# A change to a kernel

A Trainium2 kernel in raw Bass for eight cores. Each change is traced through the code before it is run; then its result is given, and at the end why.

## The inputs

From the reference program:

~~~python
D_MODEL = 1024
BATCH = 1
SEQ = 512
DEPTH = 1
CHUNK = 64
Q_BLOCK = 128
D_MIX = D_MODEL
DIFF_HEADS = 4
DIFF_QK_DIM = 64
DIFF_V_DIM = 2 * DIFF_QK_DIM
DIFF_WIDTH = DIFF_HEADS * DIFF_V_DIM
MLA_HEADS = 4
MLA_Q_RANK = 256
MLA_KV_RANK = 128
MLA_NOPE_DIM = 128
MLA_ROPE_DIM = 64
MLA_QK_DIM = MLA_NOPE_DIM + MLA_ROPE_DIM
MLA_V_DIM = 128
MLA_WIDTH = MLA_HEADS * MLA_V_DIM
ROPE_THETA = 10000.0
REL_BUCKETS = 32
REL_MAX_DIST = 128
RMS_EPS = 1e-6
NEG_INF = -1e30
COL_DIFF_Q = DIFF_HEADS * 2 * DIFF_QK_DIM
COL_DIFF_K = DIFF_HEADS * 2 * DIFF_QK_DIM
COL_DIFF_V = DIFF_WIDTH
COL_MLA_CQ = MLA_Q_RANK
COL_MLA_CKV = MLA_KV_RANK
COL_MLA_KR = MLA_ROPE_DIM
COL_GATE = D_MIX
IN_COLS = COL_DIFF_Q + COL_DIFF_K + COL_DIFF_V + COL_MLA_CQ + COL_MLA_CKV + COL_MLA_KR + COL_GATE
ML_HEADS = 4
ML_HEAD_DIM = 256
ML_W = ML_HEADS * ML_HEAD_DIM
ML_CHUNK = 64
SC_W = D_MODEL
CONV_K = 3
SB_HEADS = 16
SB_HEAD_DIM = 64
SB_W = SB_HEADS * SB_HEAD_DIM
SB_BLOCK = 128
N_BRANCH = 3
def setup_inputs(seed=0):
    out = dict(first_inputs(seed))
    for name, value in second_inputs(seed + 1).items():
        if name != "x":
            out[name + "_2"] = value
    return out
def setup_inputs(seed=0):
    import zlib
    import numpy as np
    out = dict(_drawn_inputs(seed))
    spreads = {}
    factors = {'ada_b': 3.335,
     'diff_q_norm': 8.0,
     'diff_k_norm': 6.876,
     'diff_lambda': 4.624,
     'diff_sub_norm': 2.951,
     'mla_q_a_norm': 8.0,
     'mla_kv_a_norm': 7.912,
     'mla_q_norm': 8.0,
     'mla_k_norm': 8.0,
     'ml_norm_g_2': 18.099,
     'norm_mlp_g_2': 9.589,
     'norm_final_g_2': 23.374}
    for name, (base, spread) in spreads.items():
        noise = np.random.default_rng([zlib.crc32(name.encode()), seed]).standard_normal(out[name].shape)
        drawn = base * np.exp(spread * noise) if base else spread * noise
        out[name] = __import__('jax').numpy.asarray(drawn.astype(out[name].dtype))
    for name, factor in factors.items():
        out[name] = (out[name] * factor).astype(out[name].dtype)
    return out
~~~

## The kernel

This version passes the check below. Parts that the changes do not touch are left out, as marked.

~~~python
import math
from contextlib import ExitStack
import numpy as np
import concourse.bass as bass
from concourse import mybir
F32 = mybir.dt.float32
F32R = mybir.dt.float32r
BF16 = mybir.dt.bfloat16
I32 = mybir.dt.int32
ALU = mybir.AluOpType
ACT = mybir.ActivationFunctionType
AX = mybir.AxisListType.X
P = 128
SEQ = 512
D = 1024
TT = SEQ // P
KT = D // P
HK = 4
CH = 512
N_CORES = 8
OWN = SEQ // N_CORES
# ... lines 22 to 25 left out
SPLIT = 2
# ... lines 27 to 38 left out
MLH, MLD = 4, 256
# ... lines 40 to 54 left out
def shape_constants():
# ... lines 56 to 59 left out
    for j, (_, b) in enumerate(STEPS):
# ... lines 61 to 65 left out
    heads = np.arange(MLH)
    four = np.concatenate([np.eye(MLH), heads[:, None] % 2 == np.arange(2), heads[:, None] // 2 == np.arange(2)], 1)
# ... lines 68 to 72 left out
def core_constants(core):
    at = np.arange(SEQ)
# ... lines 75 to 80 left out
    return {
        "k_mask": mask.reshape(P, 2 * TT * OWN),
        "k_rows": np.broadcast_to(rows.reshape(1, 2 * SEQ), (MLH, 2 * SEQ)),
# ... lines 84 to 88 left out
class Line:
    def __init__(self, eng, sem):
        self.eng, self.sem, self.n = eng, sem, 0
    def mark(self, ins):
        ins.then_inc(self.sem, 1)
        self.n += 1
        return self.n
    def settle(self):
        self.eng.wait_ge(self.sem, self.n)
    def then(self, ins):
        self.mark(ins)
        self.settle()
def chunk_plan(A):
# ... lines 102 to 116 left out
    h, freed = 0, {"act": 0, "dve": 0}
    for c in plan:
        c["first"], h = h, h + c["halves"]
        c["end"] = h
        freed[c["reader"]] += 1
        c["free_at"] = freed[c["reader"]]
# ... lines 123 to 130 left out
def group_plan(A):
# ... lines 132 to 138 left out
    groups += [wide("gsc", w2, GATE_COL + D), wide("gml", w2, GATE_COL), wide("gsb", w2, GATE_COL + 2 * D),
               wide("psc", A["w_sc_proj"], 0), wide("mlv", w2, ML_COL + 2 * D), wide("pml", A["w_ml_proj"], 0),
# ... lines 141 to 144 left out
def build(nc, A, ctx):
    top = [(nc.sbuf_base + 31) // 32 * 32]
    def at(name, shape, dt=F32, offset=None):
        size = (int(np.prod(shape[1:])) * (2 if dt == BF16 else 4) + 31) // 32 * 32
        if offset is None:
            offset = top[0]
            top[0] += size
        assert offset + size <= nc.sbuf_usable_end, (name, offset, size)
        return nc.alloc_sbuf_tensor_at(name, shape, dt, offset=offset)
# ... lines 154 to 163 left out
    w_hi_at = top[0]
    w_hi = [at(f"w_hi{i}", [P, HK, CH], F32R) for i in range(SPLIT)]
    w_lo = [at(f"w_lo{i}", [P, HK, CH], F32R) for i in range(SPLIT)]
# ... lines 167 to 178 left out
    rstd_x = at("rstd_x", [P, TT])
# ... lines 180 to 182 left out
    gate_b = at("gate_b", [1, D], F32, w_hi_at)
# ... lines 184 to 187 left out
    S1 = top[0]
# ... lines 189 to 192 left out
    r = Region(S1)
# ... lines 194 to 232 left out
    bias_first = at("bias_first", [P, 4, SEQ], F32, w_hi_at + 8192 * SPLIT)
# ... lines 234 to 247 left out
    r = Region(S1)
    Hh, Hl = r("h_hi", [P, KT, SEQ], F32R), r("h_lo", [P, KT, SEQ], F32R)
# ... lines 250 to 255 left out
    gf, gx, gF, gM = (r(n, [MLH, SEQ]) for n in ("gf", "gx", "gF", "gM"))
    rows = Region(rows_at)
    gates = [rows(f"sig_{n}", [P, CH]) for n in ("sc", "ml", "sb")]
    conv_at = rows.o
    sc_c, sc_zT = rows("sc_c", [P, CH]), rows("sc_zT", [P, CH])
    assert rows.o <= r.o
    sc_halo = at("sc_halo", [P, GRP * HALO // P], F32, conv_at)
    conv_a, conv_b = (at(f"conv_{n}", [P, KT, OWN], F32, conv_at + 2048 * i) for i, n in enumerate("ab"))
    gf_at = Region(rows_at + 4 * SEQ)
    m_diag, em, em2 = gf_at("m_diag", [MLH, MLH * OWN]), gf_at("em", [MLH, OWN]), gf_at("em2", [MLH, 2 * OWN])
# ... lines 266 to 270 left out
    assert r.o >= conv_at + 2 * 8192
# ... lines 272 to 280 left out
    gcol = r("gcol", [P, TT * MLH])
    den = r("den", [P, 8])
    qt_at = r.o
    qth, qtl = r("qt_hi", [P, KT, MLH * OWN], F32R), r("qt_lo", [P, KT, MLH * OWN], F32R)
    vrow = at("vrow", [MLH, 2, SEQ], F32, rows_at - 8 * SEQ)
    r1 = Region(qt_at)
    r1.o += 4 * D
    gate_row, otmp = r1("gate_row", [P, D]), r1("otmp", [P, 2, CH])
    diag = r1("diag", [P, TT, P])
    sq2 = at("sq2", [P, D], F32, sq2_at)
    assert sq2_at + 4 * D <= rows_at
    wif_at = r.o
    wifh, wifl = r("wif_hi", [P, KT, OWN], F32R), r("wif_lo", [P, KT, OWN], F32R)
    wif = r("wif", [P, KT, 8])
    d_ml = at("d_ml", [P, TT, MLH * OWN], F32, wif_at)
    r = Region(S1)
    u_ml, uT_ml = r("u_ml", [P, 2, D]), r("uT_ml", [P, KT, 2, P])
    assert r.o <= post
    r = Region(qt_at)
    p_ml, p_rs = r("p_ml", [P, TT, MLH * OWN]), r("p_rs", [P, TT, MLH * OWN])
    sp_w_at = r.o
    r = Region(qt_at)
    y_ml, y_sb = r("y_ml", [P, KT, OWN]), r("y_sb", [P, KT, OWN])
    ml_h_at = r.o
    ml_h, ml_sq = r("ml_h", [P, 2, MLD]), r("ml_sq", [P, 2, MLD])
    r = Region(w_hi_at)
    sp_at = r.o
    sp_f, sp_h = r("sp_f", [P, TT, CH]), r("sp_h", [P, TT, CH], F32R)
    sp_l = at("sp_l", [P, TT, CH], F32R, sp_at)
    sp_w = at("sp_w", [P, TT, CH], F32, sp_w_at)
    mT = at("mergedT", [P, KT, OWN], F32, sbq_at)
    h2T = at("h2T", [P, KT, OWN], F32, sbq_at + 2048)
    fin = at("fin", [P, CH], F32, mlo_at)
    uT = at("uT", [P, 4 * KT, OWN], F32, qt_at)
    g_row = at("g_row", [P, CH], F32, sp_w_at + 4096)
    sq_own = at("sq_own", [P, CH], F32, ml_h_at)
    u_st = [at(f"u_stage{i}", [P, CH], F32, sp_w_at + 2048 * i) for i in range(2)]
    psum = nc.alloc_psum_tensor("psum", [P, 8, 512], F32)
    bank = [psum[:, i, :] for i in range(8)]
    bias_d = nc.dram_tensor("bias_scratch", [16, P, SEQ], F32).ap()
    plan, groups = chunk_plan(A), group_plan(A)
    N_HALVES = plan[-1]["end"]
    pieces = [src for _, sources in groups for src in sources]
    piece_at, n = {}, 0
    for name, sources in groups:
        piece_at[name] = n
        n += len(sources)
    n_pieces = {name: len(sources) for name, sources in groups}
    def used_after(name):
        return piece_at[name] + n_pieces[name]
# ... lines 331 to 335 left out
             + [("ada", a) for a in range(N_SS, N_ADA)] + [("half", h) for h in range(b_end, e_end)])
    first_kv = [("half", e_end), ("half", e_end + 1)]
    own_fills = [("piece", i) for i in range(len(pieces))]
    n = 2 * N_PIECES
    fills += own_fills[:n - 2] + first_kv[:1] + own_fills[n - 2:n] + first_kv[1:]
    for h, count in zip(range(e_end + SPLIT, N_HALVES + SPLIT), (4, 4, 4, 4, 4, 8, 6, 2)):
        fills += own_fills[n:n + count]
        n += count
        if h < N_HALVES:
            fills.append(("half", h))
    fills += own_fills[n:]
    fill_of = {f: n for n, f in enumerate(fills)}
    slot_buf, slot_from = list(raw), [0] * RAW
    def slots(name, offset, *from_pieces):
        count = len(from_pieces)
        for i, piece in enumerate(from_pieces):
# ... lines 352 to 361 stand in the diff
    OVER_K = slots("k", post, piece_at["up0"] + 3, piece_at["up1"])
    W_HI = slots("w_hi", w_hi_at, piece_at["up1"] + 3, piece_at["down0"])
    OVER_PE = slots("pe", pe_at, N_PIECES)
    OVER_V = slots("v", post + 8192 * 2, piece_at["down0"] + 1, piece_at["down0"] + 2)
    BEFORE_H = (*OVER_U, *OVER_UT, *H_END)
    fill_slot, fill_count, last_in = [], [], {}
    for n in range(len(fills)):
        slot = min((i for i in range(len(slot_buf)) if slot_from[i] <= n), key=lambda i: last_in.get(i, i - 100))
        if fills[n][0] == "piece" and fills[n][1] < N_PIECES:
            slot = BEFORE_H[fills[n][1]]
        last_in[slot] = n
        fill_slot.append(slot)
        fill_count.append(fill_slot.count(slot))
    prev_fill = [next((m for m in range(n - 1, -1, -1) if fill_slot[m] == fill_slot[n]), None) for n in range(len(fills))]
    def chunks(*names):
        got = plan[len(seen):len(seen) + len(names)]
# ... lines 378 to 383 left out
    KV = chunks("sbk", "sbk", "sbv", "sbv")
    assert len(seen) == len(plan)
    for i, c in enumerate(plan):
        c["banks"] = [4 * (i % 2) + j for j in range(4)]
        c["prev"] = plan[i - 2] if i >= 2 else None
    for i, c in enumerate(KV):
        c["banks"] = [4, 5, 6, 7]
        c["prev"] = KV[i - 1] if i else E[1]
    SUM, TR = (0, 1), (2, 3)
# ... lines 393 to 399 left out
    hi_ready, lo_ready, half_done = sem("hi_ready"), sem("lo_ready"), sem("half_done")
    freed = {"act": sem("banks_freed_by_act"), "dve": sem("banks_freed_by_dve")}
    inputs_loaded, ada_done = sem("inputs_loaded"), sem("ada_done")
    late_loaded = sem("late_loaded")
    act_line, dve_line, pool_line = sem("act_line"), sem("dve_line"), sem("pool_line")
# ... lines 405 to 434 left out
    S = {}
    def s(name):
        if name not in S:
            S[name] = sem(name)
        return S[name]
    own_norms = []
    @block.sync
    def _(sp):
        def load(dst, src, signal):
            sp.dma_start(dst, src).then_inc(signal, 16)
        load(places[:, :], A["places"], inputs_loaded)
        load(begin[:, :], A["early"], inputs_loaded)
        by_half = [(c, i) for c in plan for i in range(c["halves"])]
        for n, (what, a) in enumerate(fills):
            slot = fill_slot[n]
            early = what == "piece" and a < N_PIECES
            prev = fills[prev_fill[n]] if prev_fill[n] is not None else None
            first = prev is None or slot >= RAW and (prev[0] == "ada" or prev[0] == "piece" and prev[1] < N_PIECES)
            if not first:
                last_what, last_a = prev
                sp.wait_ge({"ada": ada_done, "half": lo_ready, "piece": pieces_used}[last_what], last_a + 1)
                if last_what == "half" and b_end <= last_a < e_end:
                    sp.wait_ge(s("own_out"), 1)
            elif early and slot not in H_END:
                sp.wait_ge(s("d_o"), 16)
                sp.wait_ge(s("m_o"), 16)
            elif early:
# ... lines 462 to 468 stand in the diff
            elif slot in OVER_PE:
                sp.wait_ge(s("trd"), 20)
# ... lines 471 to 477 stand in the diff
            elif slot in OVER_UT:
                sp.wait_ge(pieces_used, used_after("mlv"))
            elif slot in OVER_K:
                sp.wait_ge(s("sb_z"), len(SB_UNITS))
            elif slot in W_HI and what == "piece":
                sp.wait_ge(s("sb_r"), len(SB_UNITS))
            elif slot in OVER_V:
                sp.wait_ge(s("sb_pv"), len(SB_UNITS))
            if what == "ada":
                r0, c0 = HK * P * (ADA_ORDER[a] % 2), CH * (ADA_ORDER[a] // 2)
                w, src, k = CH, A["ada_w"][r0:r0 + HK * P, c0:c0 + CH].rearrange("(k p) n -> p k n", p=P), HK
            elif what == "half":
                c, i = by_half[a]
                w, src, k = c["ncols"], half_source(c, i), HK
            else:
                src = pieces[a]
                k, w = src.shape[1], src.shape[2]
            dst = slot_buf[slot][:, 0:k * w].rearrange("p (k n) -> p k n", k=k)
            sp.dma_start(dst, src).then_inc(slot_loaded[slot], 16)
        sp.wait_ge(s("out_ready"), 1)
        for a in range(2):
            sp.dma_start(A["out"][:, CH * a:CH * a + CH], fin[OWN * a:OWN * a + OWN, :]).then_inc(s("out_stored"), 16)
        sp.wait_ge(s("out_stored"), 32)
    ncols_of = [c["ncols"] for c in plan for _ in range(c["halves"])]
    @block.gpsimd
    def _(pool):
        line = Line(pool, pool_line)
        lo_n = [b_end]
        def lo_upto(n):
            while lo_n[0] < min(n, N_HALVES):
# ... lines 508 to 512 left out
                pool.tensor_tensor(w_lo[h % SPLIT][:, :, 0:w],
                                   slot_buf[fill_slot[fill_of["half", h]]][:, 0:HK * w].rearrange("p (k n) -> p k n", k=HK),
                                   w_hi[h % SPLIT][:, :, 0:w].bitcast(F32), ALU.subtract).then_inc(lo_ready, 1)
# ... lines 516 to 542 left out
        pool.wait_ge(half_done, B[-1]["end"])
# ... lines 544 to 546 left out
        for a in range(N_SS, N_ADA):
# ... lines 548 to 555 left out
            line.settle()
# ... lines 557 to 576 left out
        lo_upto(N_HALVES)
# ... lines 578 to 582 left out
    def _(pe):
        def gemm(c, xh, xl, ready=None, before_bank=None, bank_done=None):
            if c["prev"] is not None:
                pe.wait_ge(freed[c["prev"]["reader"]], c["prev"]["free_at"])
            kind, w = c["kind"], c["ncols"]
            for i in range(c["halves"]):
                h = c["first"] + i
                pe.wait_ge(lo_ready, h + 1)
                wh, wl = w_hi[h % SPLIT], w_lo[h % SPLIT]
                for j in range(c["tiles"] if kind == "T" else w // P):
                    out = bank[c["banks"][j]][:, 0:w] if kind == "T" else bank[c["banks"][j]][:, :]
                    if before_bank is not None:
                        before_bank(i, j)
                    for k in range(HK):
                        kk = (c["halves"] - 1 - i if c["reverse"] else i) * HK + k
                        if j == 0 and ready is not None:
                            pe.wait_ge(ready[0], ready[1] + kk + 1)
                        for a, (ww, xx) in enumerate(((wh, xh), (wh, xl), (wl, xh))):
                            if kind == "T":
                                lhs, rhs = xx[:, kk, j * P:(j + 1) * P], ww[:, k, 0:w]
                            else:
                                lhs, rhs = ww[:, k, j * P:(j + 1) * P], xx[:, kk, :]
                            last = pe.matmul(out, lhs, rhs, start=(i == 0 and k == 0 and a == 0),
                                             stop=(i == c["halves"] - 1 and k == HK - 1 and a == 2))
                    if bank_done is not None and i == c["halves"] - 1 and j < c["tiles"] - 1:
                        last.then_inc(bank_done, 1)
                last.then_inc(half_done, 1)
        ORDER = (range(HK), range(HK, KT))
        def normed_transposes(last_chunk, done):
            for tiles, features in ((range(TT - 2), ORDER[::-1]), ((TT - 2,), ORDER)):
                for t in tiles:
                    pe.wait_ge(s("diag_ready"), t + 2)
                for half in features:
                    if H_BANK[half[0]] in last_chunk["banks"]:
                        pe.wait_ge(freed["dve"], last_chunk["free_at"])
# ... lines 618 to 691 left out
        def latent_transposes():
            pe.wait_ge(freed["act"], B[0]["free_at"])
# ... lines 694 to 696 left out
        def latent_products(t, side, prev):
# ... lines 698 to 701 left out
            pe.wait_ge(freed["act"], prev["free_at"])
# ... lines 703 to 730 left out
        def beside_queries(i, j):
            if (i, j) == (0, 1):
                pe.wait_ge(freed["act"], B[0]["free_at"])
# ... lines 734 to 744 left out
        gemm(B[0], H1h, H1l, ready=(s("h1_lo"), 0), before_bank=beside_latents)
        gemm(B[1], H1h, H1l, before_bank=beside_queries)
        pe.wait_ge(s("latT_ready"), 3)
        gemm(B[2], H1h, H1l, before_bank=beside_keys)
        pe.wait_ge(s("lat_out"), 2)
        gemm(B[3], H1h, H1l, before_bank=lambda i, j: j == 2 and latent_products(2 + i, 0, B[2]))
        pe.wait_ge(s("lat_out"), 4)
        gemm(B[4], H1h, H1l)
        gemm(B[5], H1h, H1l)
        pe.wait_ge(freed["act"], B[4]["free_at"])
# ... lines 755 to 757 left out
        for f, (src, ready) in enumerate(((dq, 2), (dk, 3))):
# ... lines 759 to 761 left out
            pe.wait_ge(freed["act"], B[5]["free_at"])
# ... lines 763 to 843 left out
        for a in range(2):
# ... lines 845 to 854 left out
            for n, k in enumerate(MIXED_ORDER[:-1]):
# ... lines 856 to 862 left out
        def own(k):
# ... lines 864 to 866 left out
        def by_head(w, k):
            v = w[:, k, :].rearrange("p (q a n) -> p a q n", q=2, a=2)
            return [v[:, a, :, :] for a in range(2)]
        def own_product(name, x, b, start=True, stop=True, mid=None):
            for i in range(N_PIECES):
                own_piece(name, i, x, b, halves, start, stop)
                if mid is not None and i == 1:
                    mid()
        def piece_of(name, i):
            a = piece_at[name] + i
# ... lines 877 to 879 left out
        def own_piece(name, i, x, b, moving=halves, start=True, stop=True, done=1):
            w = piece_of(name, i)
            for k in range(PIECE_K):
                for a, m in enumerate(moving(w, k)):
                    out = bank[b][OWN * a:OWN * a + OWN, :]
                    if moving is by_head:
                        out = out.rearrange("p (q n) -> p q n", q=2)
                    last = pe.matmul(out, x(PIECE_K * i + k), m, start=start and i == 0 and k == 0,
                                     stop=stop and i == N_PIECES - 1 and k == PIECE_K - 1, skip_group_check=True)
            if done:
                last.then_inc(pieces_used, done)
        def conv_piece(name, i, b, part):
# ... lines 892 to 898 left out
            own_piece(name, i, own, b)
# ... lines 900 to 903 left out
        def beside_out1(n):
# ... lines 905 to 910 left out
            elif 5 <= n <= 8:
                if n == 5:
                    pe.wait_ge(s("own_h"), 1)
                own_piece("mlq", n - 5, own, OUT_BANK[0])
            elif n >= 9:
                if n == 9:
                    pe.wait_ge(s("act_staged"), 1)
                for i in (n - 9,) if n < 11 else (2, 3):
                    own_piece("sbq", i, own, OUT_BANK[0])
# ... lines 920 to 925 left out
        gemm(E[0], M1h, M1l, before_bank=before_out1)
        pe.wait_ge(s("gate_row"), 1)
        gemm(E[1], M1h, M1l, bank_done=s("out1_rows"), before_bank=lambda i, j: beside_out1(6 + 3 * i + j))
        normed_transposes(E[1], (s("tr3_low"), s("tr3_high")))
        def gate_rows():
            pe.wait_ge(s("wif_ready"), 1)
            n = 0
            for k in range(KT):
                for ww, xx in ((wifh, Hh), (wifh, Hl), (wifl, Hh)):
                    last = pe.matmul(bank[TR[1]][0:OWN, :], ww[:, k, :], xx[:, k, :], start=(n == 0), stop=(n == 3 * KT - 1))
                    n += 1
            last.then_inc(s("ml_products"), 1)
        def key_weights(h):
            w = piece_of("wkT", h)
            for j in range(2):
                for a, m in enumerate(halves(w, j)):
                    last = pe.matmul(bank[SUM[h % 2]][OWN * a:OWN * a + OWN, :], mlqT[:, 2 * h + j, :], m, start=(j == 0),
                                     stop=(j == 1), skip_group_check=True)
            last.then_inc(pieces_used, 1)
        def gate_columns():
            pe.wait_ge(s("ml_stages"), 2)
            cols_bank = bank[TR[0]]
            for t in range(TT):
                pe.transpose(cols_bank[:, MLH * t:MLH * t + MLH], gif[0:MLH, t * P:(t + 1) * P], ident[0:MLH, 0:MLH])
            pe.matmul(cols_bank[:, 64:66], em2[:, :], four[:, 6:8], start=True, stop=True, skip_group_check=True)
            pe.matmul(cols_bank[:, 256:512], ones[0:MLH, :], m_diag[:, :], start=True, stop=True, skip_group_check=True
                      ).then_inc(s("ml_products"), 1)
        def by_conv(k):
# ... lines 954 to 959 left out
        def beside(n):
# ... lines 961 to 966 left out
            elif 5 <= n <= 8:
                if n == 5:
                    pe.wait_ge(s("act_staged"), 5)
                own_piece("mlo", n - 5, own, SUM[0], by_head)
            elif 9 <= n <= 12:
# ... lines 972 to 974 left out
                conv_piece("scc", n - 9, SUM[1], 0)
            elif 13 <= n <= 16:
                if n == 13:
                    pe.wait_ge(s("sigmoids"), 1)
                conv_piece("scu", n - 13, SUM[0], 1)
            elif 17 <= n <= 20:
                if n == 17:
                    pe.wait_ge(s("scc"), 1)
                own_piece("scb", n - 17, own, SUM[1])
            elif 21 <= n <= 22:
                if n == 21:
                    pe.wait_ge(s("sc_zT"), 1)
                for i in range(2):
                    own_piece("gsc", 2 * (n - 21) + i, own, SUM[0])
            elif 23 <= n <= 24:
                if n == 23:
                    pe.wait_ge(s("act_staged"), 7)
                for i in range(2):
                    own_piece("gml", 2 * (n - 23) + i, own, SUM[1])
            elif 25 <= n <= 26:
                if n == 25:
                    pe.wait_ge(s("sigmoids"), 2)
                for i in range(2):
                    own_piece("gsb", 2 * (n - 25) + i, own, SUM[0])
# ... lines 999 to 1016 left out
            elif n == 18:
                pe.wait_ge(s("ml_stages"), 3)
                pe.wait_ge(s("sc_zT"), 1)
                conv_transposed(0)
            elif n == 19:
                pe.wait_ge(s("sc_zT"), 2)
                conv_transposed(1)
            elif n == 22:
                pe.wait_ge(s("act_staged"), 7)
                pe.wait_ge(s("z_F"), 2)
                blocks_transposed(stage[0], TR[1])
        def before_keys(i, j):
            if i == 0:
                pe.wait_ge(s("h_lo"), KT if j else 1)
                if j == 0:
                    pe.wait_ge(s("own_split"), 1)
            beside(4 * i + j)
        gemm(KV[0], Hh, Hl, ready=(s("h_lo"), 0), before_bank=before_keys)
        for c in (1, 2):
# ... lines 1036 to 1042 stand in the diff
                for xx, qq in ((Hh, qth), (Hl, qth), (Hh, qtl)):
                    last = pe.matmul(bank[4 + t // 2][:, 256 * (t % 2):256 * (t % 2) + 256], xx[:, k, t * P:(t + 1) * P],
# ... lines 1045 to 1061 stand in the diff
                    last = pe.matmul(bank[(6, 4)[p] + a][:, :], p_rs[:, t, P * p:P * p + P], X[:, t, CH * a:CH * a + CH],
                                     start=(t == 0), stop=(t == TT - 1))
            if p == 0:
                last.then_inc(s("ml_products"), 1)
        last.then_inc(s("ml_products"), 1)
        pe.wait_ge(s("z_F"), 2)
        for p in range(2):
            for t in range(TT):
                last = pe.matmul(bank[TR[1]][:, p:p + 1], p_ml[:, t, P * p:P * p + P], ones[:, 0:1],
                                 start=(t == 0 and p == 0), stop=(t == TT - 1), skip_group_check=True)
        last.then_inc(s("ml_products"), 1)
        def sb_scores(u):
            hf, tiles = SB_UNITS[u]
            for t in tiles:
                for f in range(4):
                    last = pe.matmul(bank[4 + t][:, f * P:(f + 1) * P], sbk[:, 4 * hf + f, t * P:(t + 1) * P],
                                     sbq[:, 4 * hf + f, :], start=(f == 0), stop=True, skip_group_check=True)
            last.then_inc(s("sb_z"), 1)
        def sb_later_keys(u):
            pe.wait_ge(s("sp_split"), u + 1)
            for t in SB_UNITS[u][1]:
                for t2 in range(t, TT):
                    for part in (sp_h, sp_l):
                        last = pe.matmul(bank[4 + t][:, :], (tri if t2 == t else neg_ones)[:, :], part[:, t2, :],
                                         start=False, stop=True, skip_group_check=True)
            last.then_inc(s("sb_r"), 1)
        def sb_values(u):
            pe.wait_ge(s("sb_att"), u + 1)
            hf, tiles = SB_UNITS[u]
            for t in tiles:
                for f in range(4):
                    for a in range(2):
                        hh = 2 * (4 * hf + f) + a
                        last = pe.matmul(bank[TR[0]][SBD * a:SBD * a + SBD, f * OWN:(f + 1) * OWN],
                                         sbv[:, t, hh * SBD:(hh + 1) * SBD],
# ... lines 1097 to 1106 stand in the diff
                    last = pe.transpose(bank[TR[r % 2]][:, (2 * f + p) * P:(2 * f + p + 1) * P],
                                        u_ml[:, p, (2 * r + f) * P:(2 * r + f + 1) * P], ident[:, :])
            last.then_inc(s("tiles_transposed"), 1)
        def value_piece(i):
            pe.wait_ge(s("uT_dve"), i + 1)
            w = piece_of("mlv", i)
            for j in range(PIECE_K):
                k = PIECE_K * i + j
                for p in range(2):
                    for a in range(2):
                        hh = 2 * p + a
                        last = pe.matmul(bank[SUM[0]][OWN * a:OWN * a + OWN, MLD * p:MLD * p + MLD],
# ... lines 1119 to 1133 stand in the diff
        sb_later_keys(0)
        value_piece(2)
        value_piece(3)
        sb_later_keys(1)
        pe.wait_ge(s("sb_exp"), 1)
        sb_scores(2)
        sb_values(0)
        pe.wait_ge(s("sb_exp"), 2)
        sb_scores(3)
        pe.wait_ge(s("dve_staged"), 1)
        blocks_transposed(stage[0], TR[1])
        sb_values(1)
        def by_merged(k):
            return mT[:, k, :]
        def merged_transposed(c, b):
            for k in range(2 * c, 2 * c + 2):
# ... lines 1150 to 1164 left out
        pe.wait_ge(s("branch_out"), 2)
        own_piece("pml", 0, by_ml, SUM[0])
        own_piece("pml", 1, by_ml, SUM[0])
        sb_later_keys(2)
        own_piece("pml", 2, by_ml, SUM[0])
        own_piece("pml", 3, by_ml, SUM[0])
# ... lines 1171 to 1173 left out
        for i in range(2):
            column_half("psb", i, by_sb, SUM[1], 0)
# ... lines 1176 to 1178 left out
        for i in range(2, N_PIECES):
            last = column_half("psb", i, by_sb, SUM[1], 0)
# ... lines 1181 to 1187 left out
        own_piece("out2", 0, by_merged, SUM[0])
        pe.wait_ge(s("merged"), 4)
        merged_transposed(1, TR[0])
        own_piece("out2", 2, by_merged, SUM[0], done=0)
        pe.wait_ge(s("act_by_feature"), 5)
        own_piece("out2", 1, by_merged, SUM[0], done=2)
        own_piece("out2", 3, by_merged, SUM[0])
# ... lines 1195 to 1201 left out
        def up(g, mid=None):
            if g >= 2:
                pe.wait_ge(s("u_relu"), g - 1)
            own_product(f"up{g}", lambda k: h2T[:, k, :], SUM[g % 2], mid=mid)
# ... lines 1206 to 1223 left out
    def _(act):
        line = Line(act, act_line)
        def wait_chunk(c):
            act.wait_ge(half_done, c["end"])
        def weights_hi(h):
            w, fill = ncols_of[h], fill_of["half", h]
            act.wait_ge(*loaded(fill))
            if h >= SPLIT:
                act.wait_ge(half_done, h - SPLIT + 1)
            act.activation(w_hi[h % SPLIT][:, :, 0:w], slot_buf[fill_slot[fill]][:, 0:HK * w].rearrange("p (k n) -> p k n", k=HK),
                           ACT.Copy).then_inc(hi_ready, 1)
        def evac(c, j, dst, func=ACT.Copy, scale=1.0, src=None):
            b = bank[c["banks"][j]][:, 0:c["ncols"]] if src is None else src
            ins = act.activation(dst, b, func, scale=scale)
            if j == 3:
                ins.then_inc(freed["act"], 1)
            return ins
        def norm_hi(dst, done, hi_sem, scales, order=range(KT), banks=range(KT), own=None):
            for f in order:
                act.wait_ge(done[f // 4], f % 4 + 1)
                ins = act.activation(dst[:, f, 0:PAST], bank[banks[f]][:, 0:PAST], ACT.Copy, scale=scales(f))
                if own is not None:
                    ins = act.activation(own[:, f, :], bank[banks[f]][:, PAST:], ACT.Copy, scale=scales(f))
# ... lines 1247 to 1317 left out
        for c in B:
# ... lines 1319 to 1344 left out
            if c is B[-1]:
                act.wait_ge(half_done, c["end"] - 1)
# ... lines 1347 to 1435 left out
        norm_hi(Hh, (s("tr3_low"), s("tr3_high")), s("h_hi"), lambda f: col("mix_g", f), banks=H_BANK)
        def keys_out(i):
            wait_chunk(KV[i])
            for j in range(4):
                evac(KV[i], j, sbk[:, 4 * i + j, :])
        def values_out(i):
            wait_chunk(KV[2 + i])
            for t in range(TT):
                evac(KV[2 + i], t, sbv[:, t, CH * i:CH * i + CH])
        def key_weights_out(h):
            act.wait_ge(pieces_used, piece_at["wkT"] + h + 1)
            if h:
                act.wait_ge(s("blocks_transposed"), h + 1)
            act.activation(stage[h % 2][:, :], bank[SUM[h % 2]][:, :], ACT.Copy).then_inc(s("act_staged"), 1)
# ... lines 1450 to 1461 left out
        act.wait_ge(s("ml_products"), 1)
# ... lines 1463 to 1482 left out
        act.wait_ge(s("ml_stages"), 1)
        act.activation(em[:, :], gx[:, OWN0:], ACT.Exp, scale=-1.0).then_inc(s("em"), 1)
        act.wait_ge(pieces_used, used_after("mlo"))
        act.activation(mlo[:, :], bank[SUM[0]][:, :], ACT.Sigmoid).then_inc(s("sigmoids"), 1)
        act.wait_ge(pieces_used, used_after("scc"))
        act.wait_ge(s("ml_products"), 2)
        act.activation(sc_c[:, :], bank[SUM[1]][:, :], ACT.Copy).then_inc(s("scc"), 1)
        act.wait_ge(s("ml_stages"), 3)
        act.activation(d_ml[:, :, :], d_ml[:, :, :], ACT.Exp).then_inc(s("ml_decays"), 1)
        keys_out(1)
        act.wait_ge(pieces_used, used_after("scb"))
        act.wait_ge(s("blocks_transposed"), 5)
        act.activation(stage[0][:, :], bank[SUM[1]][:, :], ACT.Copy).then_inc(s("act_staged"), 1)
        def gate_out(name, b, dst):
            act.wait_ge(pieces_used, used_after(name))
            act.activation(dst[:, :], bank[b][:, :], ACT.Sigmoid).then_inc(s("sigmoids"), 1)
        gate_out("gsc", SUM[0], gates[0])
        act.wait_ge(s("blocks_transposed"), 3 + MLH)
        act.activation(by_feature(scb[:, :, :]), both_halves(TR[1]), ACT.Copy).then_inc(s("act_by_feature"), 1)
        values_out(0)
# ... lines 1503 to 1509 stand in the diff
            t = SB_UNITS[u][1][1]
            return x[:, t:t + 2, :]
        z_all = psum[:, 4:8, :]
        def sb_logs(u):
            act.wait_ge(s("sb_z"), u + 1)
            if u >= 2:
                act.wait_ge(s("sb_r"), 2)
            f = tiles_of(u, sp_f)
            line.then(act.activation(f, tiles_of(u, z_all), ACT.Abs))
            line.then(act.activation(f, f, ACT.Exp, scale=-1.0))
            act.activation(f, f, ACT.Ln, bias=1.0).then_inc(s("sb_ln"), 1)
        def sb_exps(u):
            act.wait_ge(s("sb_r"), u + 1)
            if u >= 2:
                act.wait_ge(s("sb_pv"), u - 1)
# ... lines 1525 to 1542 left out
        for c in range(2):
            act.wait_ge(s("blocks_transposed"), 5 + MLH + c)
# ... lines 1545 to 1550 left out
        def up_out(g):
            act.wait_ge(pieces_used, used_after(f"up{g}"))
            if g >= 2:
                act.wait_ge(s("blocks_transposed"), 7 + MLH + g - 1)
            else:
                act.wait_ge(s("rstd_ready"), own_norms[0])
            act.activation(u_st[g % 2][:, :], bank[SUM[g % 2]][:, :], ACT.Relu, scale=rstd[:, 0:1]).then_inc(s("u_relu"), 1)
        def up_by_feature(g):
            act.wait_ge(s("blocks_transposed"), 7 + MLH + g + 1)
# ... lines 1560 to 1566 left out
    def _(dve):
        line = Line(dve, dve_line)
        hi_n, lo_n = [b_end], [0]
        def lo_upto(n):
            while lo_n[0] < n:
# ... lines 1572 to 1574 left out
                dve.tensor_tensor(w_lo[h % SPLIT][:, :, 0:w],
                                  slot_buf[fill_slot[fill_of["half", h]]][:, 0:HK * w].rearrange("p (k n) -> p k n", k=HK),
                                  w_hi[h % SPLIT][:, :, 0:w].bitcast(F32), ALU.subtract).then_inc(lo_ready, 1)
                lo_n[0] += 1
        def hi_upto(n):
            while hi_n[0] < min(n, N_HALVES):
# ... lines 1581 to 1584 left out
                dve.wait_ge(half_done, h - SPLIT + 1)
                if h == B[-1]["end"]:
                    dve.wait_ge(s("pool_set"), 5)
                dve.tensor_copy(w_hi[h % SPLIT][:, :, 0:w],
                                slot_buf[fill_slot[fill]][:, 0:HK * w].rearrange("p (k n) -> p k n", k=HK)).then_inc(hi_ready, 1)
                hi_n[0] += 1
        def wait_chunk(c):
            hi_upto(c["end"] + SPLIT)
            dve.wait_ge(half_done, c["end"])
# ... lines 1594 to 1597 left out
        def norm_lo(dst, hi, hi_sem, lo_sem, scales, order=range(KT), banks=range(KT), n0=0):
            for n, f in enumerate(order):
# ... lines 1600 to 1614 left out
        for i, (gain, width) in enumerate((("dq", DQK), ("mqn", MQK), ("mqp", MQK))):
            line.mark(dve.tensor_scalar(q_gain[:, i:i + 1], col(gain), -width ** -0.5, None, ALU.mult))
        line.settle()
        line.mark(dve.tensor_scalar(thr[:, :], thr[:, :], col("theta"), col("not_mask"), ALU.add, ALU.mult))
        line.mark(dve.tensor_copy(lim[:, :], lim_i[:, :]))
        line.settle()
# ... lines 1621 to 1630 left out
        line.settle()
# ... lines 1632 to 1650 left out
        def modulation_of(half):
            dve.wait_ge(s("mod_cols"), 2 * half + 2)
            shift, scale = (slice(8 * i + 4 * half, 8 * i + 4 * half + 4) for i in range(2))
            own = slice(4 * half, 4 * half + 4)
# ... lines 1655 to 1657 left out
            line.then(dve.tensor_scalar(scale_cols[:, own], mod[:, scale], 1.0, None, ALU.add))
            line.then(dve.tensor_tensor(scale_cols[:, own], scale_cols[:, own], col("norm_g", own.start, 4), ALU.mult))
# ... lines 1660 to 1685 left out
        line.settle()
# ... lines 1687 to 1692 left out
        line.settle()
# ... lines 1694 to 1701 left out
        def rope(x1, x2):
# ... lines 1703 to 1706 left out
            line.settle()
            line.mark(dve.tensor_tensor(x1, rt[0][:, :, :], rt[1][:, :, :], ALU.subtract))
            line.mark(dve.tensor_tensor(x2, rt[2][:, :, :], rt[3][:, :, :], ALU.add))
            line.settle()
        dve.wait_ge(freed["act"], B[0]["free_at"])
# ... lines 1712 to 1720 left out
        line.settle()
# ... lines 1722 to 1726 left out
        line.settle()
# ... lines 1728 to 1733 left out
        line.settle()
        line.mark(dve.tensor_scalar(turns2[:, :], turns[:, :], 0.25, None, ALU.add))
        line.settle()
# ... lines 1737 to 1754 left out
        dve.wait_ge(freed["act"], B[1]["free_at"])
# ... lines 1756 to 1762 left out
        dve.wait_ge(freed["act"], B[2]["free_at"])
# ... lines 1764 to 1775 left out
        line.settle()
# ... lines 1777 to 1835 left out
        def head_gated(h):
# ... lines 1837 to 1849 left out
            line.settle()
# ... lines 1851 to 1880 left out
        line.settle()
# ... lines 1882 to 1896 left out
        line.settle()
        hi_upto(E[0]["end"] + 1)
        dve.wait_ge(half_done, E[0]["end"])
# ... lines 1900 to 1902 left out
        ins.then_inc(freed["dve"], 1)
# ... lines 1904 to 1906 left out
        line.then(dve.tensor_copy(Hh[:, :, PAST:], h_own[:, :, :]))
        dve.tensor_tensor(Hl[:, :, PAST:], h_own[:, :, :], Hh[:, :, PAST:].bitcast(F32), ALU.subtract).then_inc(s("own_split"), 1)
        for t in range(TT - 1):
            dve.wait_ge(*((s("out1_rows"), t + 1) if t < TT - 2 else (half_done, E[1]["end"])))
# ... lines 1911 to 1917 left out
        dve.engine_nop().then_inc(freed["dve"], 1)
        row_mean(2)
        row_diag(2)
        norm_lo(Hl, Hh, s("h_hi"), s("h_lo"), lambda f: col("mix_g", f), banks=H_BANK)
        hi_upto(E[1]["end"] + SPLIT)
        line.mark(dve.tensor_copy(rstd_x[:, :], rstd[:, 0:TT]))
# ... lines 1924 to 1926 left out
        line.settle()
# ... lines 1928 to 1942 left out
        hi_upto(KV[1]["first"] + 1)
# ... lines 1944 to 1950 left out
        line.then(dve.tensor_tensor(gif[0:MLH, :], gif[0:MLH, :], gF[:, :], ALU.subtract))
        line.then(dve.tensor_tensor(gif[0:MLH, :], gif[0:MLH, :], vrow[:, 1, :], ALU.add))
        line.then(dve.tensor_tensor_scan(gx[:, :], gM[:, :], gif[0:MLH, :], 0.0, ALU.mult, ALU.max))
        line.then(dve.tensor_copy(gM[:, OWN0:], gx[:, OWN0:]))
        dve.tensor_tensor(gx[:, OWN0:], gF[:, OWN0:], gM[:, OWN0:], ALU.add).then_inc(s("ml_stages"), 1)
        for h in range(MLH):
            line.mark(dve.tensor_scalar(m_diag[:, OWN * h:OWN * h + OWN], gM[:, OWN0:], four[:, h:h + 1], None, ALU.mult))
        dve.wait_ge(s("em"), 1)
        line.settle()
# ... lines 1960 to 1963 left out
        ins.then_inc(s("ml_stages"), 1)
        hi_upto(KV[1]["end"])
        def by_head(x):
            return x.rearrange("p (h t) -> p h t", h=MLH)
        cols_bank = bank[TR[0]]
        dve.wait_ge(s("ml_products"), 2)
        line.mark(dve.tensor_copy(den[:, 2:4], cols_bank[:, 64:66]))
        line.then(dve.tensor_copy(gcol[:, :], cols_bank[:, 0:TT * MLH]))
        for t in range(TT):
            line.mark(dve.tensor_tensor(by_head(d_ml[:, t, :]), bc(gcol[:, MLH * t:MLH * t + MLH], MLH, OWN),
                                        by_head(cols_bank[:, 256:512]), ALU.subtract))
        line.settle()
        dve.tensor_scalar(d_ml[:, :, :], d_ml[:, :, :], 0.0, None, ALU.min).then_inc(s("ml_stages"), 1)
        hi_upto(KV[2]["end"])
        dve.wait_ge(pieces_used, used_after("scu"))
        dve.wait_ge(s("scc"), 1)
        dve.tensor_tensor(sc_zT[:, :], bank[SUM[0]][:, :], sc_c[:, :], ALU.mult).then_inc(s("sc_zT"), 1)
# ... lines 1981 to 1985 left out
        dve.tensor_copy(by_feature(sc_z[:, :, 2:]), both_halves(TR[0])).then_inc(s("z_F"), 1)
        dve.wait_ge(s("tiles_transposed"), 2)
        halo_z = bank[TR[1]][:, 0:2 * P].rearrange("p (b q t) -> p q b t", b=2, q=P // HALO)
        dve.tensor_copy(sc_z[:, :, 0:2].rearrange("p (q b) t -> p q b t", b=2), halo_z[:, :, :, HALO - 2:]).then_inc(s("z_F"), 1)
        hi_upto(KV[3]["first"] + 1)
        def mask_of(kind, t, n):
            return own_mask[:, kind, t, :].rearrange("p (o t) -> p o t", o=1).broadcast_to([P, n, OWN])
        dve.wait_ge(s("z_F"), 2)
        tap = lambda i: bc(col("conv", KT * i, KT), KT, OWN)
        line.mark(dve.tensor_tensor(conv_a[:, :, :], sc_z[:, :, 2:OWN + 2], tap(2), ALU.mult))
        line.mark(dve.tensor_tensor(conv_b[:, :, :], sc_z[:, :, 1:OWN + 1], tap(1), ALU.mult))
        line.settle()
        line.then(dve.tensor_tensor(conv_a[:, :, :], conv_a[:, :, :], conv_b[:, :, :], ALU.add))
        line.then(dve.tensor_tensor(conv_b[:, :, :], sc_z[:, :, 0:OWN], tap(0), ALU.mult))
        line.then(dve.tensor_tensor(conv_a[:, :, :], conv_a[:, :, :], conv_b[:, :, :], ALU.add))
        dve.wait_ge(s("act_by_feature"), 3)
# ... lines 2002 to 2022 stand in the diff
            dve.wait_ge(pieces_used, used_after(name))
            dve.wait_ge(s("sigmoids"), 2 + gate)
            if n:
                dve.wait_ge(s("merged"), n)
            product = dve.tensor_tensor(gates[gate][:, :], bank[b][:, :], gates[gate][:, :], ALU.mult)
            if n:
# ... lines 2029 to 2038 stand in the diff
        dve.reciprocal(den[:, 0:2], den[:, 4:6]).then_inc(s("ml_rden"), 1)
        def sums_out(r):
            dve.wait_ge(s("tiles_transposed"), 2 + r + 1)
            for i in range(2):
                f = 2 * r + i
                ins = dve.tensor_scalar(uT_ml[:, f, :, :].rearrange("p q t -> p (q t)"), bank[TR[r % 2]][:, 256 * i:256 * i + 256],
                                        col("mix_g", f), None, ALU.mult)
                if i == 0:
                    line.mark(ins)
            line.settle()
            ins.then_inc(s("uT_dve"), 1)
        z_all = psum[:, 4:8, :]
        def by_query(x):
            return x.rearrange("p (h t) -> p h t", t=OWN)
        def tiles_of(u, x):
            t = SB_UNITS[u][1][1]
            return x[:, t:t + 2, :]
        def sb_softplus(u):
# ... lines 2057 to 2059 left out
            for t in SB_UNITS[u][1]:
                line.mark(dve.tensor_tensor(by_query(sp_f[:, t, :]), by_query(sp_f[:, t, :]), mask_of(0, t, 8), ALU.mult))
            line.settle()
            line.then(dve.tensor_copy(hi, f))
            dve.tensor_tensor(tiles_of(u, sp_l), f, hi.bitcast(F32), ALU.subtract).then_inc(s("sp_split"), 1)
        def sb_weights(u):
            dve.wait_ge(s("sb_exp"), u + 1)
            for n, t in enumerate(SB_UNITS[u][1]):
                ins = dve.scalar_tensor_tensor(by_query(sp_w[:, t, :]), by_query(sp_w[:, t, :]), 1.0, mask_of(0, t, 8),
# ... lines 2069 to 2071 left out
            line.settle()
# ... lines 2073 to 2078 left out
        dve.wait_ge(pieces_used, used_after("mlv"))
        dve.wait_ge(s("sigmoids"), 1)
        for p in range(2):
            ps = slice(MLD * p, MLD * p + MLD)
            ins = dve.scalar_tensor_tensor(ml_h[:, p, :], bank[SUM[0]][:, ps], den[:, p:p + 1], mlo[:, ps], ALU.mult, ALU.mult)
            if p == 0:
                line.mark(ins)
        line.settle()
# ... lines 2087 to 2094 left out
        gated(0, "psc", SUM[1], 0)
        dve.wait_ge(s("blocks_transposed"), 4 + MLH)
# ... lines 2097 to 2103 left out
        line.settle()
        ins.then_inc(s("branch_out"), 1)
# ... lines 2106 to 2108 left out
        gated(1, "pml", SUM[0], 1)
        sb_weights(3)
        for c in range(2):
# ... lines 2112 to 2117 left out
            line.then(dve.tensor_tensor(gates[2][:, cs], bank[(SUM[1], 4)[c]][:, cs], gates[2][:, cs], ALU.mult))
# ... lines 2119 to 2121 left out
        dve.tensor_tensor(x_own[:, :], x_own[:, :], bank[SUM[0]][:, :], ALU.add).then_inc(s("x_row"), 1)
# ... lines 2123 to 2126 left out
        dve.wait_ge(s("blocks_transposed"), 7 + MLH)
# ... lines 2128 to 2142 left out
def kernel(x, c, positions, rel_bias, ada_w, ada_b, norm_g, w_in, diff_q_norm, diff_k_norm, diff_lambda,
# ... lines 2144 to 2159 left out
    b_if[0:MLH, 0], b_if[32:32 + MLH, 0] = f(b_if_2).reshape(8)[:MLH], f(b_if_2).reshape(8)[MLH:]
# ... lines 2161 to 2176 left out
    for core in range(N_CORES):
# ... lines 2178 to 2192 left out
        own = {"x": f(x)[0][order], "cols": pack, "places": places, **masks}
        in_maps.append({**shared, **{"in_" + n: np.ascontiguousarray(a) for n, a in own.items()}})
# ... lines 2195 to 2201 left out
~~~

## The check

Each version is built for the chip and then run in the instruction-level simulator with its race detector on. The run must end, and the outputs must be finite and agree with the reference within bounds. A version can fail by a data race, a semaphore race, a deadlock, NaN or inf, wrong values, a read of memory that it has not written, or a refusal by the build. The simulator fills memory that was never written with NaN and refuses most reads of bytes that still belong to an earlier tile.

## Change 1, to the kernel above

~~~diff
--- before.py
+++ after.py
@@ -352,10 +352,10 @@
             slot_buf.append(at(f"slot_{name}{i}", [P, HK * CH], F32, offset + 8192 * i))
             slot_from.append(fill_of["piece", piece])
         return range(len(slot_buf) - count, len(slot_buf))
-    W_LO = slots("w_lo", w_hi_at + 8192 * SPLIT, piece_at["mlv"], piece_at["mlv"] + 3)
-    H_END = slots("h_end", S1 + 8192 * 2, piece_at["mlv"] + 1, piece_at["pml"])
-    OVER_OWN = slots("own", conv_at, piece_at["mlv"] + 2, piece_at["up0"] + 2)
-    OVER_D = slots("d", wif_at, piece_at["pml"] + 1)
+    W_LO = slots("w_lo", w_hi_at + 8192 * SPLIT, piece_at["mlv"], piece_at["mlv"] + 2)
+    H_END = slots("h_end", S1 + 8192 * 2, piece_at["mlv"] + 3, piece_at["pml"])
+    OVER_OWN = slots("own", conv_at, piece_at["mlv"] + 1, piece_at["up0"] + 2)
+    OVER_D = slots("d", wif_at, piece_at["pml"] + 3)
     OVER_X = slots("x", S0, piece_at["psb"], piece_at["psb"] + 1)
     OVER_U = slots("u", S1, piece_at["psb"] + 3)
     OVER_UT = slots("uT", S1 + 8192, piece_at["up0"] + 1)
@@ -462,7 +462,9 @@
                 sp.wait_ge(s("tr2_low"), 4)
                 sp.wait_ge(s("tr2_high"), 4)
             elif slot in (*W_LO, *H_END) and what == "piece":
-                sp.wait_ge(half_done, N_HALVES - (slot in (W_LO[0], H_END[0])))
+                sp.wait_ge(half_done, N_HALVES - (slot == W_LO[0]))
+                if slot in H_END:
+                    sp.wait_ge(s("ml_products"), 4)
             elif slot in OVER_OWN:
                 sp.wait_ge(pieces_used, used_after("gsb" if slot == OVER_OWN[0] else "psc"))
                 sp.wait_ge(s("branch_out"), 1)
@@ -471,7 +473,7 @@
             elif slot in OVER_D:
                 sp.wait_ge(s("ml_stages"), 4)
             elif slot in OVER_X:
-                sp.wait_ge(s("ml_products"), 5)
+                sp.wait_ge(s("ml_products"), 6)
                 sp.wait_ge(s("x_own"), 32)
             elif slot in OVER_U:
                 sp.wait_ge(s("tiles_transposed"), 6)
@@ -1036,7 +1038,18 @@
             beside(8 * c)
             gemm(KV[c], Hh, Hl, before_bank=lambda i, j: (i, j) != (0, 0) and beside(8 * c + 4 * i + j))
         beside(24)
-        pe.wait_ge(freed["act"], KV[2]["free_at"])
+        beside(25)
+        def beside_values(i, j):
+            if (i, j) > (0, 1):
+                beside(24 + 4 * i + j)
+            if i == 1 and j % 2:
+                if j == 1:
+                    pe.wait_ge(s("branch_out"), 1)
+                    pe.wait_ge(s("sigmoids"), 3)
+                own_piece("psc", j // 2, by_conv, SUM[1])
+        gemm(KV[3], Hh, Hl, before_bank=beside_values)
+        own_piece("psc", 2, by_conv, SUM[1])
+        pe.wait_ge(freed["act"], KV[3]["free_at"])
         for t in range(TT):
             n = 0
             for k in range(KT):
@@ -1045,17 +1058,10 @@
                                      qq[:, k, :], start=(n == 0 and t % 2 == 0), stop=(n == 3 * KT - 1),
                                      skip_group_check=True)
                     n += 1
-        last.then_inc(s("ml_products"), 1)
-        beside(25)
-        pe.wait_ge(s("ml_stages"), 4)
-        gemm(KV[3], Hh, Hl, before_bank=lambda i, j: (i, j) > (0, 1) and beside(24 + 4 * i + j))
-        beside(32)
-        pe.wait_ge(s("branch_out"), 1)
-        pe.wait_ge(s("sigmoids"), 3)
-        for i in range(2):
-            own_piece("psc", i, by_conv, SUM[1])
+            if t % 2:
+                last.then_inc(s("ml_products"), 1)
+        own_piece("psc", 3, by_conv, SUM[1])
         pe.wait_ge(s("ml_stages"), 5)
-        pe.wait_ge(freed["act"], KV[3]["free_at"])
         for p in range(2):
             for a in range(2):
                 for t in range(TT):
@@ -1097,10 +1103,6 @@
                                          sp_w[:, t, (2 * f + a) * OWN:(2 * f + a + 1) * OWN], start=(f == 0 and t == TT - 1),
                                          stop=(t == 0), skip_group_check=True)
             last.then_inc(s("sb_pv"), 1)
-        pe.wait_ge(s("u_act"), 2)
-        sb_scores(0)
-        pe.wait_ge(s("u_dve"), 2)
-        sb_scores(1)
         def sums_transposed(r):
             for f in range(2):
                 for p in range(2):
@@ -1119,15 +1121,17 @@
                                          uT_ml[:, k, p, OWN * a:OWN * a + OWN], w[:, j, MLD * hh:MLD * hh + MLD],
                                          start=(k == 0 and p == 0), stop=(k == KT - 1), skip_group_check=True)
             last.then_inc(pieces_used, 1)
+        pe.wait_ge(s("u_act"), 2)
+        sb_scores(0)
+        pe.wait_ge(s("u_dve"), 2)
         sums_transposed(0)
         pe.wait_ge(s("ml_rden"), 1)
         sums_transposed(1)
-        own_piece("psc", 2, by_conv, SUM[1])
+        sb_scores(1)
         pe.wait_ge(s("uT_dve"), 1)
         sums_transposed(2)
         pe.wait_ge(s("uT_dve"), 2)
         sums_transposed(3)
-        own_piece("psc", 3, by_conv, SUM[1])
         pe.wait_ge(s("sigmoids"), 4)
         value_piece(0)
         value_piece(1)
@@ -1503,7 +1507,7 @@
         gate_out("gml", SUM[1], gates[1])
         gate_out("gsb", SUM[0], gates[2])
         values_out(1)
-        act.wait_ge(s("ml_products"), 4)
+        act.wait_ge(s("ml_products"), 5)
         for a in range(2):
             act.activation(u_ml[:, 0, CH * a:CH * a + CH], bank[6 + a][:, :], ACT.Copy).then_inc(s("u_act"), 1)
         def tiles_of(u, x):
@@ -2002,21 +2006,22 @@
         dve.tensor_tensor(y_sc[:, :, :], conv_a[:, :, :], scb[:, :, :], ALU.mult).then_inc(s("branch_out"), 1)
         hi_upto(N_HALVES)
         dve.wait_ge(s("ml_decays"), 1)
-        dve.wait_ge(s("ml_products"), 3)
         for i in range(2):
+            dve.wait_ge(s("ml_products"), 3 + i)
             ins = dve.tensor_tensor(p_ml[:, 2 * i:2 * i + 2, :], bank[4 + i][:, :].rearrange("p (t n) -> p t n", t=2),
                                     d_ml[:, 2 * i:2 * i + 2, :], ALU.mult)
             if i == 0:
                 line.then(ins)
-        ins.then_inc(s("ml_stages"), 1)
-        dve.wait_ge(s("ml_stages"), 4)
-        for t in range(TT):
-            line.mark(dve.tensor_tensor(by_head(p_ml[:, t, :]), by_head(p_ml[:, t, :]), mask_of(1, t, MLH), ALU.mult))
-        line.settle()
-        for t in range(TT):
-            ins = dve.tensor_scalar(p_rs[:, t, :], p_ml[:, t, :], rstd_x[:, t:t + 1], None, ALU.mult)
-            if t < TT - 1:
-                line.mark(ins)
+            else:
+                ins.then_inc(s("ml_stages"), 1)
+                dve.wait_ge(s("ml_stages"), 4)
+            for t in (2 * i, 2 * i + 1):
+                line.mark(dve.tensor_tensor(by_head(p_ml[:, t, :]), by_head(p_ml[:, t, :]), mask_of(1, t, MLH), ALU.mult))
+            line.settle()
+            for t in (2 * i, 2 * i + 1):
+                ins = dve.tensor_scalar(p_rs[:, t, :], p_ml[:, t, :], rstd_x[:, t:t + 1], None, ALU.mult)
+                if t < TT - 1:
+                    line.mark(ins)
         line.settle()
         ins.then_inc(s("ml_stages"), 1)
         def gated(n, name, b, gate):
@@ -2029,10 +2034,10 @@
                 line.then(product)
                 product = dve.tensor_tensor(gates[0][:, :], gates[0][:, :], gates[gate][:, :], ALU.add)
             product.then_inc(s("merged"), 1)
-        dve.wait_ge(s("ml_products"), 5)
+        dve.wait_ge(s("ml_products"), 6)
         for a in range(2):
             dve.tensor_copy(u_ml[:, 1, CH * a:CH * a + CH], bank[4 + a][:, :]).then_inc(s("u_dve"), 1)
-        dve.wait_ge(s("ml_products"), 6)
+        dve.wait_ge(s("ml_products"), 7)
         line.then(dve.tensor_scalar(den[:, 4:6], bank[TR[1]][:, 0:2], -1.0, None, ALU.mult))
         line.then(dve.tensor_tensor(den[:, 4:6], bank[TR[1]][:, 0:2], den[:, 4:6], ALU.max))
         line.then(dve.tensor_tensor(den[:, 4:6], den[:, 4:6], den[:, 2:4], ALU.max))
~~~

### Trace

1. The diff, hunk by hunk.
 - Slots: `mlv+3` goes to H_END, `mlv+2` to W_LO, `mlv+1` to OVER_OWN and `pml+3` to OVER_D.
 - Sync queue: W_LO and H_END wait on `half_done`, H_END adds `ml_products` 4, and OVER_X goes from 5 to 6.
 - PE: `gemm(KV[3])` moves ahead of the score products, `psc` pieces 0 and 1 run beside it, `beside(32)` goes, and the wait on `ml_stages` 4 goes. Score products increment `ml_products` after t=1 and after t=3.
 - PE: `sb_scores(0)`, `sb_scores(1)` and `psc` pieces move.
 - Act: `ml_products` 4 becomes 5.
 - DVE: `p_ml` and `p_rs` are built per half i, waiting on `3 + i`; later waits become 6 and 7.

2. The count of `ml_products`. `gate_rows` gives 1 and `gate_columns` gives 2. Scores t=1 and t=3 give 3 and 4, p=0 gives 5, p=1 gives 6, and the row sums give 7. Act waits 5 before reading banks 6 and 7. DVE waits 6 before banks 4 and 5, then 7 before `bank[TR[1]]`. Each printed waiter matches its new number.

3. Do the sync fills still arrive? `fills` is walked in order. `mlv` piece 0 takes W_LO[0] (half_done N_HALVES-1). Piece 1 takes OVER_OWN[0] and waits for `gsb` used and `branch_out` 1. Piece 2 takes W_LO[1], and piece 3 takes H_END[0] with `ml_products` 4. PE reaches 4 using only `psc` pieces 0 to 2, and the `psc` group stands ahead of `mlv` in `groups`. No printed wait makes those loads depend on `mlv`.

4. What lies under H_END? `Hh` is KT*SEQ*4 = 16384 bytes at S1 and `Hl` the next 16384. H_END starts at S1+16384, so it lies on `Hl`. The scores now read `Hl` after KV[3]; the second increment, on `last` of t=3, is value 4. Matmuls complete in program order according to the Trainium skill's TensorE page, so 4 covers every read of `Hl`. The new wait closes that.

5. KV[3] in banks 4 to 7. `gemm` waits `freed["act"]` for KV[2] before its first write. The scores then wait `KV[3]["free_at"]`, raised by `values_out(1)` when j reaches 3. Act reaches it after gates `gsc`, `gml` and `gsb`; the last `gsb` pieces are issued by `beside(26)`, inside KV[3]. No cycle appears here. For the second KV[3] half, DVE runs `hi_upto(N_HALVES)` after `branch_out` 1; that needs convolution steps issued at n up to 22 and the `scb` transposes at 22, all before KV[3] starts. The body of `beside` for 27 to 32 is partly left out, so the removed `beside(32)` cannot be judged.

6. `psc` in SUM[1]. At (i,j)=(1,1) PE waits `branch_out` 1 (y_sc written) and `sigmoids` 3. The `sigmoids` are mlo, gsc, gml, gsb, so 3 means `gml` has been read out of SUM[1]. Piece 0 is there, piece 1 at (1,3), 2 after the gemm and 3 after the scores. `pieces_used` keeps piece order behind `gsb`.

7. Bank sharing in the split scores. t=0,1 write bank 4 and t=2,3 write bank 5. With `ml_products` 3, DVE reads bank 4 while PE writes bank 5: different banks. DVE reads bank 5 only at 4. The PSUM side is clean. PE rewrites banks 6/7 and then 4/5 only after `ml_stages` 5.

8. DVE chaining. For i=0 `line.then(ins)` settles, the masks for t=0,1 are marked and settled, then `p_rs` t=0,1 are marked. For i=1 the product increments `ml_stages` to 4 and DVE waits for it; masks for 2,3 settle; `p_rs` t=2 is marked, and t=3 carries the increment to 5. `d_ml` is last read by the i=1 product, and the i=0 product was settled earlier, so OVER_D's `ml_stages` 4 holds.

9. Where do `p_ml` and `p_rs` lie? Code: `qt_at = r.o` followed at once by `qth, qtl = r("qt_hi", [P, KT, MLH * OWN], F32R), ...`. Later: `r = Region(qt_at)` and `p_ml, p_rs = r("p_ml", [P, TT, MLH * OWN]), ...`. With OWN = 64, a row of 256 fp32 is 1024 bytes. `qth` covers qt_at+0 to 8192, k at 1024*k. `p_ml` covers 0 to 4096 and `p_rs` 4096 to 8192. Both lie exactly on `qth`. Does anything hold the DVE's first writes until `qth` has been read for the last time?

10. The old order: DVE waited `ml_products` 3, raised after t=3, so all reads of `qth` were over. New order, by hand:
 - PE t=0: k=0..7 reads `Hh`/`Hl` with `qth[:, k, :]` and `qtl`, into bank 4.
 - PE t=1: the same; its last matmul raises `ml_products` to 3.
 - PE t=2 begins at once and reads `qth[:, 0, :]` (bytes 0 to 1024) twice, then k=1, and so on; 24 matmuls, then 24 more for t=3.
 - DVE i=0 passes `ml_products` 3 (once `ml_decays` is in) and writes `p_ml[:, 0:2, :]`, bytes 0 to 2048, which are `qth` k=0 and 1. It masks them in place, then writes `p_rs` t=0,1 at bytes 4096 to 6144, which are `qth` k=4 and 5.
 Between the increment and PE's t=2,3 loop the PE has no wait on DVE; the next is `pe.wait_ge(s("ml_stages"), 5)`, after the loop. DVE's wait for `ml_products` 4 comes only at i=1, after all those writes. So the reads of `qth` at t=2,3 and the writes are unordered in both directions.

11. Could another order rescue it? `ml_decays` comes from act, but act raises it before `keys_out(1)`, long before the scores; it does not follow t=3. PE start of t=2 needs nothing of DVE. The overlap is therefore not closed by any printed line, and it would also put decayed products in place of queries for t=2,3.

12. The rest, briefly. `sb_scores(0)` still follows `u_act` 2 and `sb_scores(1)` now follows `u_dve` 2 and further transposes. `u_ml` lies on `Hh` and act writes it at `ml_products` 5, after all scores. OVER_X waits 6, which is the end of the `X` products.

13. Weighing. Slot moves and renumbered waits hold in the printed lines. The fault is the early half of `p_ml`/`p_rs` written over `qth` while the t=2 and t=3 products still read it, present on every schedule as unordered accesses. Wrong values would only follow from it. The forecast is that the race detector reports a data race in SBUF.

Verdict before the run: it fails with a data race (chance of passing: 4 in 100).

### Result

The version failed with a data race.

~~~text
RaceCondition: Single-core race (core 0)
WRITE(p_ml_197) without proper synchronization with prior op READ(qt_hi_184) which is PE instruction #2437, but this WRITE is only synchronized with PE instructions through #2435.
Prior Instruction I-3520 :  PE Matmult out=[dt.float32@psum_set+2560:[[4096, 128], [1, 256]]] in=[dt.float32r@qt_hi_184_set:[[2048, 128], [1, 256]], dt.float32r@h_lo_150_set+256:[[4096, 128], [1, 128]]] start_tensor_calc=False stop_tensor_calc=False tile_size=(128, 128) tile_position=(0, 0) 
Current Instruction I-5967 : DVE TensorTensor wait:S[ml_products]>=3 out=[dt.float32@p_ml_197_set:[[1024, 128], [1, 512]]] in=[dt.float32@psum_set+2048:[[4096, 128], [1, 512]], dt.float32@d_ml_194_set:[[1024, 128], [1, 512]]] op=AluOpType.mult  update:S[dve_line]++1
~~~

## Trying a fix

Step 10 found it: the write of `p_ml_197` after `ml_products` 3 knows PE only through #2435, while #2437 reads `qt_hi_184`. A repair must keep `p_ml` and `p_rs` unwritten until 4; `d_ml` can hold the early product in place, so the split survives.

~~~diff
--- before.py
+++ after.py
@@ -472,5 +472,5 @@
                 sp.wait_ge(s("trd"), 20)
             elif slot in OVER_D:
-                sp.wait_ge(s("ml_stages"), 4)
+                sp.wait_ge(s("ml_stages"), 5)
             elif slot in OVER_X:
                 sp.wait_ge(s("ml_products"), 6)
@@ -2009,13 +2009,14 @@
         for i in range(2):
             dve.wait_ge(s("ml_products"), 3 + i)
-            ins = dve.tensor_tensor(p_ml[:, 2 * i:2 * i + 2, :], bank[4 + i][:, :].rearrange("p (t n) -> p t n", t=2),
+            ins = dve.tensor_tensor(d_ml[:, 2 * i:2 * i + 2, :], bank[4 + i][:, :].rearrange("p (t n) -> p t n", t=2),
                                     d_ml[:, 2 * i:2 * i + 2, :], ALU.mult)
             if i == 0:
                 line.then(ins)
+                dve.wait_ge(s("ml_products"), 4)
             else:
                 ins.then_inc(s("ml_stages"), 1)
                 dve.wait_ge(s("ml_stages"), 4)
             for t in (2 * i, 2 * i + 1):
-                line.mark(dve.tensor_tensor(by_head(p_ml[:, t, :]), by_head(p_ml[:, t, :]), mask_of(1, t, MLH), ALU.mult))
+                line.mark(dve.tensor_tensor(by_head(p_ml[:, t, :]), by_head(d_ml[:, t, :]), mask_of(1, t, MLH), ALU.mult))
             line.settle()
             for t in (2 * i, 2 * i + 1):
~~~

The first product needs only bank 4 and `d_ml`, so it may run beside t=2 and t=3. Every write over `qt_hi` now follows `ml_products` 4. The masks read `d_ml`, so OVER_D waits for `ml_stages` 5, which needs no later piece and adds no cycle. No bytes or increments are added. The main risk is a second fault in the moved KV[3], slots or `psc` pieces, partly behind left-out lines. Chance of passing: 77 in 100.

The patched version passed the check.

The pass confirms that no PE read of `qt_hi` still races with DVE; the patched version was not run on a chip. The patch cures the fault: only the i=0 product, now in `d_ml`, may run before `ml_products` 4. It gives up the early masks and the early `p_rs` half, and it holds the OVER_D load until `ml_stages` 5, which the masks' reads of `d_ml` require. Giving `p_ml` and `p_rs` bytes that the scores do not read would be another place to mend, so keeping them unwritten until 4 is what the present overlay asks, not what every repair must do. No hunk was tested alone.

## Why change 1 failed

An increment that lets a consumer start covers only the reads issued up to it. The rule comes from the overlay at `qt_at`: DVE may write bytes there only after the last score product that reads those bytes, and every row of `qth` is still read at t=3. Before the change the one increment after t=3, awaited before the first product, protected the same overlay.

The overview page of the Trainium skill states that engines run independently and that unsynchronised access to the same memory is a real hazard. A chip could therefore give wrong values: t=2 and t=3 could read products in place of queries (not run).

The trace in hindsight. The forecast was right. Steps 9 and 10 decided it, and they hold. Step 3's "takes" rests partly on inference, since the slot is picked by `min(... key=lambda i: last_in.get(i, i - 100))`, and the `slots` arguments give only the earliest fill. Step 5 rests on the left-out body of `beside` and says so. The patched version keeps the change's slot list, bank order and `ml_products` counts, and alters only where the product is held, one added DVE wait and the OVER_D wait, so its pass settles the doubts about fills, counts and banks for the simulator, not for the chip.

To carry over. When one completion increment is split so that a consumer may start on the first half, check whether the consumer's outputs lie on operands that the second half still reads, not only whether the PSUM halves differ.
